# Extra clock-keeping matmuls on the tensor engine around the first attention block and its output projection

A Trainium2 kernel in raw Bass, reviewed for correctness before it was run.

## The reference

~~~python
import math
import jax, jax.numpy as jnp
from jax import lax
import numpy as np
D_MODEL = 1024
BATCH = 1
SEQ = 256
DEPTH = 2
CHUNK = 64
N_A_LAYERS = DEPTH // 2
N_B_LAYERS = DEPTH - N_A_LAYERS
N_DENSE_LAYERS = (DEPTH + 1) // 2
N_MOE_LAYERS = DEPTH // 2
A_QK_DIM = 64
A_V_DIM = 2 * A_QK_DIM
A_HEADS = D_MODEL // (2 * A_QK_DIM)
A_QK_WIDTH = A_HEADS * 2 * A_QK_DIM
A_V_WIDTH = A_HEADS * A_V_DIM
B_HEAD_DIM = 64
B_Q_HEADS = D_MODEL // B_HEAD_DIM
B_KV_HEADS = 4
B_GROUP = B_Q_HEADS // B_KV_HEADS
WINDOW = 128
WINDOW_CHUNKS = WINDOW // CHUNK
BAND = WINDOW_CHUNKS * CHUNK
N_BUCKETS = 32
MAX_DISTANCE = 128
N_BIAS_HEADS = B_Q_HEADS
D_FF = 2816
N_EXPERTS = 8
TOP_K = 2
D_EXPERT = 3584
Q_BLOCK = 128
MOE_BLOCK = 256
ADA_SCALE = 0.5
EPS = 1e-6
NEG_INF = -1e30
kernel_name = "yoco_diffattn_swa_sink_moe_encoder"
def rms_norm(x, g):
    xf = x.astype(jnp.float32)
    y = xf * lax.rsqrt(jnp.mean(xf * xf, axis=-1, keepdims=True) + EPS)
    return (y * g.astype(jnp.float32)).astype(x.dtype)
def modulate(h, shift, scale):
    return h * (1 + scale[:, None, :]) + shift[:, None, :]
def t5_bucket(rel):
    nb = N_BUCKETS // 2
    ret = (rel > 0).astype(np.int32) * nb
    n = np.abs(rel)
    max_exact = nb // 2
    large = max_exact + (np.log(np.maximum(n, 1) / max_exact) / np.log(MAX_DISTANCE / max_exact)
                         * (nb - max_exact)).astype(np.int32)
    large = np.minimum(large, nb - 1)
    return (ret + np.where(n < max_exact, n, large)).astype(np.int32)
def swiglu(h, w_in, w_out):
    g, u = jnp.split(h @ w_in, 2, axis=-1)
    return (jax.nn.silu(g) * u) @ w_out
def diff_attention(h, w_qkv, q_gain, k_gain, lam_vec, subln_gain, w_o, rel_bias, lam_init):
    B, S, _ = h.shape
    qkv = h @ w_qkv
    q = qkv[..., :A_QK_WIDTH].reshape(B, S, A_HEADS, 2, A_QK_DIM)
    k = qkv[..., A_QK_WIDTH:2 * A_QK_WIDTH].reshape(B, S, A_HEADS, 2, A_QK_DIM)
    v = qkv[..., 2 * A_QK_WIDTH:].reshape(B, S, A_HEADS, A_V_DIM)
    q = rms_norm(q, q_gain) * (A_QK_DIM ** -0.5)
    k = rms_norm(k, k_gain)
    lam = (jnp.exp(jnp.sum(lam_vec[0] * lam_vec[1]).astype(jnp.float32))
           - jnp.exp(jnp.sum(lam_vec[2] * lam_vec[3]).astype(jnp.float32)) + lam_init)
    outs = []
    for i in range(S // Q_BLOCK):
        q0, L = i * Q_BLOCK, (i + 1) * Q_BLOCK
        qpos = np.arange(q0, L)
        kpos = np.arange(L)
        mask = jnp.asarray((kpos[None, :] // CHUNK) <= (qpos[:, None] // CHUNK))
        bias = jnp.take(rel_bias, jnp.asarray(t5_bucket(kpos[None, :] - qpos[:, None])), axis=0)
        bias = bias.reshape(Q_BLOCK, L, A_HEADS, 2).transpose(3, 2, 0, 1).astype(jnp.float32)
        logits = jnp.einsum('bqhmd,bkhmd->mbhqk', q[:, q0:L], k[:, :L]).astype(jnp.float32)
        logits = jnp.where(mask, logits + bias[:, None], NEG_INF)
        p = jax.nn.softmax(logits, axis=-1)
        attn = p[0] - lam * p[1]
        outs.append(jnp.einsum('bhqk,bkhe->bqhe', attn.astype(v.dtype), v[:, :L]))
    o = jnp.concatenate(outs, axis=1)
    o = rms_norm(o, subln_gain) * (1.0 - lam_init)
    return o.reshape(B, S, A_V_WIDTH) @ w_o
def shared_window_kv(x, cond, ada_w, ada_b, norm_g, w_kv, k_gain):
    B, S, _ = x.shape
    nC = S // CHUNK
    shift, scale = jnp.split(cond @ ada_w + ada_b, 2, axis=-1)
    h = modulate(rms_norm(x, norm_g), shift, scale)
    k, v = jnp.split(h @ w_kv, 2, axis=-1)
    k = rms_norm(k.reshape(B, nC, CHUNK, B_KV_HEADS, B_HEAD_DIM), k_gain)
    v = v.reshape(B, nC, CHUNK, B_KV_HEADS, B_HEAD_DIM)
    def band(t):
        tp = jnp.concatenate([jnp.zeros_like(t[:, :WINDOW_CHUNKS - 1]), t], axis=1)
        return jnp.concatenate([tp[:, i:i + nC] for i in range(WINDOW_CHUNKS)], axis=2)
    return band(k), band(v)
def window_attention(h, w_q, q_gain, sinks, w_o, k_band, v_band, band_bias, band_mask):
    B, S, _ = h.shape
    nC = S // CHUNK
    q = (h @ w_q).reshape(B, nC, CHUNK, B_KV_HEADS, B_GROUP, B_HEAD_DIM)
    q = rms_norm(q, q_gain) * (B_HEAD_DIM ** -0.5)
    logits = jnp.einsum('bcqhgd,bcjhd->bchgqj', q, k_band).astype(jnp.float32) + band_bias
    logits = jnp.where(band_mask[None, :, None, None, None, :], logits, NEG_INF)
    sink = sinks.astype(jnp.float32).reshape(B_KV_HEADS, B_GROUP, 1, 1)
    m = jnp.maximum(jnp.max(logits, axis=-1, keepdims=True), sink)
    p = jnp.exp(logits - m)
    p = p / (jnp.sum(p, axis=-1, keepdims=True) + jnp.exp(sink - m))
    o = jnp.einsum('bchgqj,bcjhe->bcqhge', p.astype(v_band.dtype), v_band)
    return o.reshape(B, S, B_Q_HEADS * B_HEAD_DIM) @ w_o
def moe_swiglu(h, w_router, b_router, w_in, w_out):
    B, S, D = h.shape
    t = h.reshape(-1, D)
    N = t.shape[0]
    M = N * TOP_K
    logits = (t @ w_router + b_router).astype(jnp.float32)
    top_val, top_idx = lax.top_k(logits, TOP_K)
    wts = jax.nn.softmax(top_val, axis=-1).astype(t.dtype)
    flat_e = top_idx.reshape(-1).astype(jnp.int32)
    flat_tok = jnp.repeat(jnp.arange(N, dtype=jnp.int32), TOP_K)
    flat_w = wts.reshape(-1)
    order = jnp.argsort(flat_e)
    e_sorted = flat_e[order]
    counts = jnp.bincount(flat_e, length=N_EXPERTS)
    padded = ((counts + MOE_BLOCK - 1) // MOE_BLOCK) * MOE_BLOCK
    pad_end = jnp.cumsum(padded)
    pad_start = pad_end - padded
    start = jnp.cumsum(counts) - counts
    dest = pad_start[e_sorted] + jnp.arange(M, dtype=jnp.int32) - start[e_sorted]
    n_blocks = (M + N_EXPERTS * (MOE_BLOCK - 1) + MOE_BLOCK - 1) // MOE_BLOCK
    P = n_blocks * MOE_BLOCK
    buf_tok = jnp.zeros((P,), jnp.int32).at[dest].set(flat_tok[order])
    buf_w = jnp.zeros((P,), t.dtype).at[dest].set(flat_w[order])
    block_start = jnp.arange(n_blocks, dtype=jnp.int32) * MOE_BLOCK
    block_expert = jnp.minimum(jnp.sum(pad_end[None, :] <= block_start[:, None], axis=1),
                               N_EXPERTS - 1)
    x_blocks = t[buf_tok].reshape(n_blocks, MOE_BLOCK, D)
    def expert_block(args):
        xb, e = args
        return swiglu(xb, w_in[e], w_out[e])
    y = lax.map(expert_block, (x_blocks, block_expert)).reshape(P, D)
    out = jnp.zeros_like(t).at[buf_tok].add(y * buf_w[:, None])
    return out.reshape(B, S, D)
def setup_inputs(seed: int = 0) -> dict:
    key = jax.random.key(seed)
    ks = iter(jax.random.split(key, 40))
    D = D_MODEL
    def w(shape, fan_in, scale=1.0):
        return jax.random.normal(next(ks), shape, jnp.float32) * (scale * fan_in ** -0.5)
    def gain(shape):
        return 1.0 + 0.05 * jax.random.normal(next(ks), shape, jnp.float32)
    def small(shape, s):
        return s * jax.random.normal(next(ks), shape, jnp.float32)
    return {
        "x": jax.random.normal(next(ks), (BATCH, SEQ, D), jnp.float32),
        "c": jax.random.normal(next(ks), (BATCH, D), jnp.float32),
        "ada_w": w((DEPTH, D, 6 * D), D, ADA_SCALE),
        "ada_b": small((DEPTH, 6 * D), 0.02),
        "norm_attn": gain((DEPTH, D)),
        "norm_ffn": gain((DEPTH, D)),
        "rel_bias": small((N_BUCKETS, N_BIAS_HEADS), 0.5),
        "a_w_qkv": w((N_A_LAYERS, D, 2 * A_QK_WIDTH + A_V_WIDTH), D),
        "a_q_norm": gain((N_A_LAYERS, A_QK_DIM)),
        "a_k_norm": gain((N_A_LAYERS, A_QK_DIM)),
        "a_lambda": small((N_A_LAYERS, 4, A_QK_DIM), 0.1),
        "a_subln": gain((N_A_LAYERS, A_V_DIM)),
        "a_w_o": w((N_A_LAYERS, A_V_WIDTH, D), A_V_WIDTH),
        "kv_ada_w": w((D, 2 * D), D, ADA_SCALE),
        "kv_ada_b": small((2 * D,), 0.02),
        "kv_norm": gain((D,)),
        "kv_w": w((D, 2 * B_KV_HEADS * B_HEAD_DIM), D),
        "kv_k_norm": gain((B_HEAD_DIM,)),
        "b_w_q": w((N_B_LAYERS, D, B_Q_HEADS * B_HEAD_DIM), D),
        "b_q_norm": gain((N_B_LAYERS, B_HEAD_DIM)),
        "b_sinks": small((N_B_LAYERS, B_Q_HEADS), 0.5),
        "b_w_o": w((N_B_LAYERS, B_Q_HEADS * B_HEAD_DIM, D), B_Q_HEADS * B_HEAD_DIM),
        "ffn_w_in": w((N_DENSE_LAYERS, D, 2 * D_FF), D),
        "ffn_w_out": w((N_DENSE_LAYERS, D_FF, D), D_FF),
        "moe_router_w": w((N_MOE_LAYERS, D, N_EXPERTS), D),
        "moe_router_b": small((N_MOE_LAYERS, N_EXPERTS), 0.01),
        "moe_w_in": w((N_MOE_LAYERS, N_EXPERTS, D, 2 * D_EXPERT), D),
        "moe_w_out": w((N_MOE_LAYERS, N_EXPERTS, D_EXPERT, D), D_EXPERT),
    }
def reference(x, c, ada_w, ada_b, norm_attn, norm_ffn, rel_bias,
              a_w_qkv, a_q_norm, a_k_norm, a_lambda, a_subln, a_w_o,
              kv_ada_w, kv_ada_b, kv_norm, kv_w, kv_k_norm,
              b_w_q, b_q_norm, b_sinks, b_w_o,
              ffn_w_in, ffn_w_out,
              moe_router_w, moe_router_b, moe_w_in, moe_w_out):
    S = x.shape[1]
    nC = S // CHUNK
    cond = jax.nn.silu(c)
    qo = np.arange(CHUNK)
    jo = np.arange(BAND)
    band_rel = jo[None, :] - (WINDOW_CHUNKS - 1) * CHUNK - qo[:, None]
    band_bias = jnp.take(rel_bias, jnp.asarray(t5_bucket(band_rel)), axis=0)
    band_bias = band_bias.transpose(2, 0, 1).reshape(B_KV_HEADS, B_GROUP, CHUNK, BAND)
    band_bias = band_bias.astype(jnp.float32)
    band_mask = jnp.asarray((np.arange(nC)[:, None] - (WINDOW_CHUNKS - 1)
                             + (jo // CHUNK)[None, :]) >= 0)
    k_band = v_band = None
    for l in range(DEPTH):
        mod = cond @ ada_w[l] + ada_b[l]
        sh_a, sc_a, g_a, sh_f, sc_f, g_f = jnp.split(mod, 6, axis=-1)
        h = modulate(rms_norm(x, norm_attn[l]), sh_a, sc_a)
        if l < N_A_LAYERS:
            y = diff_attention(h, a_w_qkv[l], a_q_norm[l], a_k_norm[l], a_lambda[l], a_subln[l],
                               a_w_o[l], rel_bias, 0.8 - 0.6 * math.exp(-0.3 * l))
        else:
            j = l - N_A_LAYERS
            y = window_attention(h, b_w_q[j], b_q_norm[j], b_sinks[j], b_w_o[j],
                                 k_band, v_band, band_bias, band_mask)
        x = x + g_a[:, None, :] * y
        h = modulate(rms_norm(x, norm_ffn[l]), sh_f, sc_f)
        if l % 2 == 0:
            y = swiglu(h, ffn_w_in[l // 2], ffn_w_out[l // 2])
        else:
            y = moe_swiglu(h, moe_router_w[l // 2], moe_router_b[l // 2],
                           moe_w_in[l // 2], moe_w_out[l // 2])
        x = x + g_f[:, None, :] * y
        if l == N_A_LAYERS - 1:
            k_band, v_band = shared_window_kv(x, cond, kv_ada_w, kv_ada_b, kv_norm, kv_w,
                                              kv_k_norm)
    return x
_drawn_inputs = setup_inputs
def setup_inputs(seed=0):
    import zlib
    import numpy as np
    out = dict(_drawn_inputs(seed))
    spreads = {}
    factors = {'norm_attn': 3.619,
     'a_q_norm': 5.012,
     'a_k_norm': 6.124,
     'a_subln': 2.823,
     'kv_ada_b': 4.77,
     'kv_norm': 3.817,
     'kv_k_norm': 7.118,
     'b_q_norm': 8.0,
     'b_sinks': 8.0,
     'moe_router_b': 13.69}
    for name, (base, spread) in spreads.items():
        noise = np.random.default_rng([zlib.crc32(name.encode()), seed]).standard_normal(out[name].shape)
        drawn = base * np.exp(spread * noise) if base else spread * noise
        out[name] = __import__('jax').numpy.asarray(drawn.astype(out[name].dtype))
    for name, factor in factors.items():
        out[name] = (out[name] * factor).astype(out[name].dtype)
    return out
~~~

## The kernel before

This version passed the check below.

Parts that the change does not touch are left out, as marked.

~~~python
import math
from contextlib import ExitStack
from itertools import islice
import concourse.bass as bass
import numpy as np
from concourse import mybir
ALU = mybir.AluOpType
ACT = mybir.ActivationFunctionType
AX = mybir.AxisListType.X
F32 = mybir.dt.float32
F32R = mybir.dt.float32r
I32 = mybir.dt.int32
P = 128
D = 1024
KT = D // P
TB = 2
UNIT = 1024
RAW_SLOTS = 12
SPLIT_SLOTS = 6
ADA_SLOTS = 4
HEADS = 8
NBIAS = 16
D_FF = 2816
FC = 256
FF_STEPS = D_FF // FC
N_EXP = 8
D_EXP = 3584
EC = 512
E_STEPS = D_EXP // EC
EPS = 1e-6
NEG = -1e30
LAM_INIT = 0.8 - 0.6 * math.exp(-0.3 * 0)
SPAN = 3 * P
S_BUFS = 4
TOEP_SLOTS = 2 * (TB * D // SPAN)
U_QKV = 0
U_WO = U_QKV + 3 * KT
U_FF = U_WO + KT
FF_IN = KT // 2
FF_OUT = FC // P
U_KV = U_FF + FF_STEPS * (FF_IN + FF_OUT)
U_BQ = U_KV + KT // 2
U_BO = U_BQ + KT
U_MOE = U_BO + KT
E_IN = KT
E_OUT = EC // P
E_UNITS = E_IN + E_OUT
MOE_STEPS = N_EXP * E_STEPS
U_END = U_MOE + MOE_STEPS * E_UNITS
MOD0 = (0, 1, 2, 3, 4, 6)
MOD1 = (0, 1, 2, 3, 4, 5)
MODKV = (7, 8)
ADA_EARLY = 5
LATE_SLOTS = MODKV + (MOD0[5],) + MOD1
LATE_SHIFT_F, LATE_SCALE_F, LATE_GATE_F = 6, 7, 8
ADA_SHARED = ADA_EARLY + LATE_SHIFT_F + 1
FF_PRODUCTS = (6, 6, 6, 6, 6, 6, 5, 5, 5, 5)
FF_SUMS = {2: 0, 3: 1, 4: 2, 6: 3, 7: 4, 9: 5}
assert sum(FF_PRODUCTS) == (LATE_SHIFT_F + 1) * KT
S_SPARE = {"A": 5, "B": 0}
CST_IDENT, CST_TRI, CST_IOTA, CST_ONES, CST_LOWER = 0, 128, 256, 384, 512
CST_COLS = 512 + N_EXP * N_EXP
RING_ADA = ((U_KV, LATE_SCALE_F), (U_MOE, LATE_GATE_F))
# ... lines 64 to 87 left out
def trunk(nc, t):
    ctx = ExitStack()
    with ctx:
        def sb(name, shape, dtype=F32):
            return ctx.enter_context(nc.sbuf_tensor(name, shape, dtype))
        def sem(name):
            return ctx.enter_context(nc.semaphore(name))
        WRAW = sb("WRAW", [P, RAW_SLOTS, UNIT])
        WHI = sb("WHI", [P, SPLIT_SLOTS, UNIT], F32R)
        WLO = sb("WLO", [P, SPLIT_SLOTS, UNIT], F32R)
        MOD = sb("MOD", [P, 9, D])
        SHR = sb("SHR", [P, 4 * D])
        X = sb("X", [P, TB, D])
        H = sb("H", [P, TB, D])
        HT_HI = sb("HT_HI", [P, KT, TB * P], F32R)
        HT_LO = sb("HT_LO", [P, KT, TB * P], F32R)
        Q = sb("Q", [P, TB, D])
        AT_HI = sb("AT_HI", [P, 512], F32R)
        AT_LO = sb("AT_LO", [P, 512], F32R)
        W4 = sb("W4", [P, D])
        S = sb("S", [P, 2, 2, 256])
        CST = sb("CST", [P, CST_COLS])
# ... lines 110 to 129 left out
        PS = ctx.enter_context(nc.psum_tensor("PS", [P, 8, 512], F32))
        H_ROWS = nc.dram_tensor("h_rows", (TB * P, D), F32)
        Y_ROWS = nc.dram_tensor("y_rows", ((N_EXP - 1) * P, D), F32)
        TOEP = nc.dram_tensor("toep_rows", (NBIAS, P, SPAN), F32)
# ... lines 134 to 137 left out
        ADA = SHR[:, :].rearrange("p (s n) -> p s n", s=ADA_SLOTS)
        BIAS = SHR[:, :].rearrange("p (h k) -> p h k", h=NBIAS)
        GB = S[:, :, :, :].rearrange("p a b k -> p (a b k)")
        K = MOD[:, 7:9, :]
        V = H
        onehot = W4[0:32, 512:512 + SPAN]
        PT = W4[:, :].rearrange("p (n m k) -> p n m k", n=2, m=2)
# ... lines 145 to 153 left out
        FSIL = Q[:, 0, 0:512].rearrange("p (i f) -> p i f", i=TB)
        FACT = Q[:, 0, 512:1024].rearrange("p (i f) -> p i f", i=TB)
        KBT = MOD[:, 7, :].rearrange("p (j k) -> p j k", j=4)
        KV = MOD[:, 8, :].rearrange("p (i n) -> p i n", i=TB)
        KDUP = MOD[:, 6, :].rearrange("p (i j c d) -> p i j c d", i=TB, j=4, c=2)
        SEL = SHR[:, 0:2048].rearrange("p (e i s) -> p e i s", e=N_EXP, i=TB)
        by_expert = W4[0:N_EXP, 512:512 + TB * P]
        SELW = SHR[:, 2048:2304].rearrange("p (i s) -> p i s", i=TB)
        SELT = SHR[:, 2304:2560]
        Y = MOD[:, 2, :]
        EACT = MOD[:, 3, 0:512]
        ESIL = MOD[:, 4, 0:512]
        XG = MOD[:, 6, :]
        SCATTER = (5, 0)
        PICKED = ((MOD[:, 0, :], MOD[:, 1, :]), (MOD[:, 7, :], MOD[:, 8, :]))
        XT_HI = HT_HI[:, 0:4, :].rearrange("p a (b s) -> p (a b) s", b=2)
        XT_LO = HT_LO[:, 0:4, :].rearrange("p a (b s) -> p (a b) s", b=2)
# ... lines 171 to 266 left out
        SMALL = 13
# ... lines 268 to 738 left out
        def _(dve):
            chain = Chain(dve, dve_chain)
            V_ = nc.vector
# ... lines 742 to 1089 left out
                        lo(u, 5, 6)
                    else:
                        lo(u, *range(0, 7))
                    at_lo(s - 1)
                    lo(u, *range(7, 12))
                    act(s)
                def steps(e, before=None):
                    turn = e * E_STEPS
                    step(Units(base, turn, E_UNITS) if not isinstance(e, int) else Units(base + turn * E_UNITS),
                         turn + 1, before)
                    with dve.Fori(1, E_STEPS - 1) as j:
                        step(Units(base, turn + j, E_UNITS), j + (turn + 1))
                def turn_over(e):
                    xt(e + 1)
                    last = e * E_STEPS + (E_STEPS - 1)
                    step(Units(base, last, E_UNITS) if not isinstance(e, int) else Units(base + last * E_UNITS),
                         last + 1)
                base = U_MOE + p * MOE_STEPS * E_UNITS
                xt(0)
                slots()
                lo(Units(base), *range(0 if p else 6, 8))
                base += E_IN
                act(0)
                rows()
                selw()
                steps(0)
                turn_over(0)
                with dve.Fori(1, N_EXP - 1) as e:
                    steps(e, e - 1)
                    turn_over(e)
                e = N_EXP - 1
                turn = e * E_STEPS
                step(Units(base + turn * E_UNITS), turn + 1, e - 1)
                for j in range(1, E_STEPS - 1):
                    step(Units(base + (turn + j) * E_UNITS), turn + j + 1)
                    if j >= 2:
                        add_picked(j - 2)
                assert E_STEPS - 3 == 2 * TB
                lo(Units(base + (MOE_STEPS - 1) * E_UNITS), 0, 1)
                at_lo(MOE_STEPS - 1)
                lo(Units(base + (MOE_STEPS - 1) * E_UNITS), 2, 3)
                dve.wait_ge(w_used, base + (MOE_STEPS - 1) * E_UNITS + E_OUT)
                dve.wait_ge(y_stored, 16 * (N_EXP - 1) * (p + 1))
                dve.wait_ge(x_picked, 2 * TB * (p + 1))
                for half in range(2):
                    cols = slice(half * 512, half * 512 + 512)
                    V_.tensor_tensor(Y[:, cols], PS[:, 3 + half, :], MOD[:, MOD1[5], cols], ALU.mult
                                     ).then_inc((ey_half, ey_ready)[half], 1)
                for half in range(2):
                    cols = slice(half * 512, half * 512 + 512)
                    for i in range(TB):
                        dve.wait_ge(sc_psum, 2 * TB * p + TB * half + i + 1)
                        V_.tensor_tensor(X[:, i, cols], X[:, i, cols], PS[:, SCATTER[i] + half, :], ALU.add
                                         ).then_inc(out_ready, 1)
            over = overflow_flag(dve)
            dve.wait_ge(mod_ready, 4 + 2 * (LATE_GATE_F + 1))
            moe(0)
            with dve.If(over > 0):
                moe(1)
                dve.nop()
        @block.tensor
        def _(pe):
            def mm(out, a, b, start=True, stop=True):
                return nc.tensor.matmul(out, a, b, start=start, stop=stop)
            def split_mm(out, a_hi, a_lo, w_hi_ap, w_lo_ap, start, stop):
                mm(out, a_hi, w_hi_ap, start, False)
                mm(out, a_hi, w_lo_ap, False, False)
                return mm(out, a_lo, w_hi_ap, False, stop)
            def split_ready(u, k):
                pe.wait_ge(w_lo, u.count(k) + 1)
            def project(u, k0, bank, ks=range(KT)):
                for k in ks:
                    split_ready(u, k0 + k)
                    s = u.split(k0 + k)
                    for i in range(TB):
                        rows = slice(i * P, i * P + P)
                        for half in range(2):
                            cols = slice(half * 512, half * 512 + 512)
                            last = split_mm(PS[:, bank + 2 * i + half, :], HT_HI[:, k, rows], HT_LO[:, k, rows],
                                            WHI[:, s, cols], WLO[:, s, cols], k == 0, k == KT - 1)
                    last.then_inc(w_used, 1)
            def ht_transposes(src, ready, counts):
                for i in range(TB):
                    pe.wait_ge(ready, counts[i])
                    for k in range(KT):
                        at = (k % 2) * 256 + i * P
                        last = nc.tensor.transpose(PS[:, k // 2, at:at + P], src[:, i, k * P:(k + 1) * P], ident)
                        if i == TB - 1 and k % 2:
                            last.then_inc(ht_psum, 1)
            def block_transposes(src, first_bank, total):
                for n in range(4):
                    i, hb = n // 2, n % 2
                    for h in range(4):
                        c = hb * 512 + h * P
                        last = nc.tensor.transpose(PS[:, first_bank + n, h * P:(h + 1) * P],
                                                   src[:, i, c:c + P], ident)
                    last.then_inc(total, 1)
            def keep_clock(bank, count):
                for _ in range(count):
                    mm(PS[:, bank, :], HT_HI[:, 0, 0:P], HT_HI[:, 0:2, :].rearrange("p k s -> p (k s)"))
            def attention(a):
                sems = attn[a]
                def logits(n):
                    i, h = n // HEADS, n % HEADS
                    if n >= 2:
                        pe.wait_ge(sems["biased"], n - 1)
                    for m in range(2):
                        rows = slice(m * 64, m * 64 + 64)
                        if a == "A":
                            keys = K[rows, 0:i + 1, h * P:(h + 1) * P]
                        else:
                            keys = KBT[rows, h // 2, 0:(i + 1) * P]
                        last = mm(PS[:, 2 * (n % 2) + m, 0:(i + 1) * P], Q[rows, i, h * P:(h + 1) * P], keys)
                    last.then_inc(sems["logits"], 1)
                def transposes(n):
                    i = n // HEADS
                    if a == "A":
                        pe.wait_ge(sems["probs"], n + 1)
                    else:
                        pe.wait_ge(sems["expd"], 2 * n + 2)
                    if n >= 2:
                        pe.wait_ge(sems["pt_ready"], n - 1)
                    for m in range(1 if a == "A" else 2):
                        for kt in range(i + 1):
                            at = m * 256 + kt * P
                            last = nc.tensor.transpose(PS[:, 4 + n % 2, at:at + P],
                                                       s_buf(a, n)[:, m, kt * P:(kt + 1) * P], ident)
                    last.then_inc(sems["pt_psum"], 1)
                def products(n):
                    i, h = n // HEADS, n % HEADS
                    pe.wait_ge(sems["pt_ready"], n + 1)
                    if n >= 1:
                        pe.wait_ge(sems["o_ready"], n)
                    bank = 6
                    if a == "A":
                        for kt in range(i + 1):
                            last = mm(PS[:, bank, 0:P], PT[:, n % 2, 0, kt * P:(kt + 1) * P],
                                      V[:, kt, h * P:(h + 1) * P], kt == 0, kt == i)
                    else:
                        j = h // 2
                        for m in range(2):
                            for kt in range(i + 1):
                                last = mm(PS[:, bank, m * 64:(m + 1) * 64], PT[:, n % 2, m, kt * P:(kt + 1) * P],
                                          KV[:, kt, 256 + j * 64:256 + (j + 1) * 64], kt == 0, kt == i)
                    last.then_inc(sems["pv"], 1)
                n_all = TB * HEADS
                logits(0)
                logits(1)
                logits(2)
                if a == "A":
                    pe.wait_ge(v_copied, TB)
                for n in range(n_all):
                    if n + 3 < n_all:
                        logits(n + 3)
                    transposes(n)
                    if n:
                        products(n - 1)
                    keep_clock(7, 2)
                products(n_all - 1)
            pe.wait_ge(toep_in, 32)
            for h in range(NBIAS):
                if h >= 4:
                    pe.wait_ge(toep_sbuf, h - 3)
                mm(PS[:, 4 + h % 4, 0:SPAN], relb[:, h:h + 1].broadcast_to([32, P]), onehot).then_inc(toep_mm, 1)
            pe.wait_ge(cst_landed, 16)
            def mod_sums(c, slot, bank):
                pe.wait_ge(ada_used, KT * (c + 1))
                for half in range(2):
                    mm(PS[:, bank + half, :], ones, MOD[:, slot, half * 512:half * 512 + 512]
                       ).then_inc(mod_sum, 1)
            def ada_on_pe(g, bank):
                slot = LATE_SLOTS[RING_ADA[g][1]]
                pe.wait_ge(modb_landed, 64)
                for half in range(2):
                    mm(PS[:, bank + half, :], ones, MOD[:, slot, half * 512:half * 512 + 512], True, False)
                for k in range(KT):
                    place = ring_ada(g * KT + k)
                    raw = place % RAW_SLOTS
                    pe.wait_ge(w_landed[raw], 16 * (place // RAW_SLOTS + 1))
                    for half in range(2):
                        last = mm(PS[:, bank + half, :], condT[:, k:k + 1].broadcast_to([P, P]),
                                  WRAW[:, raw, half * 512:half * 512 + 512], False, k == KT - 1)
                    last.then_inc(ada_pe, 1)
            pe.wait_ge(toep_sbuf, NBIAS)
            mod_sums(0, MOD0[0], 4)
            mod_sums(1, MOD0[1], 6)
            u = Units(U_QKV)
            ht_transposes(H, h_ready, (1, 2))
            pe.wait_ge(ht_lo, 4)
            project(u, 0, 4)
            project(u, KT, 0)
            pe.wait_ge(qk_norm, 2)
            project(u, 2 * KT, 4, range(0, 4))
            pe.wait_ge(qk_norm, 4)
            block_transposes(Q, 0, qkt_psum)
            project(u, 2 * KT, 4, range(4, 6))
            pe.wait_ge(qkt_ready, 4)
            block_transposes(K, 0, qkt_psum)
            project(u, 2 * KT, 4, range(6, KT))
            pe.wait_ge(qkt_ready, 8)
            attention("A")
            mod_sums(2, MOD0[2], 4)
            pe.wait_ge(attn["A"]["o_ready"], TB * HEADS)
            mod_sums(3, MOD0[3], 6)
            ht_transposes(Q, h_ready, (3, 4))
            pe.wait_ge(ht_lo, 8)
            pe.wait_ge(mod_ready, 4)
            project(Units(U_WO), 0, 4)
            mod_sums(4, MOD0[4], 0)
            ht_transposes(H, h_ready, (5, 6))
            pe.wait_ge(ht_lo, 12)
            def f_in(u, k0, ks, first, last):
                for k in ks:
                    split_ready(u, k0 + k)
                    s = u.split(k0 + k)
                    for kt in range(2):
                        cols, kk = slice(kt * 512, kt * 512 + 512), 2 * k + kt
                        for i in range(TB):
                            rows = slice(i * P, i * P + P)
                            x = split_mm(PS[:, i, :], HT_HI[:, kk, rows], HT_LO[:, kk, rows], WHI[:, s, cols],
                                         WLO[:, s, cols], kk == 0, kk == KT - 1)
                    x.then_inc(w_used, 1)
            def f_transposes(n):
                pe.wait_ge(act_ready, n)
                for c in range(2):
                    for i in range(TB):
                        last = nc.tensor.transpose(PS[:, 2, c * 256 + i * P:c * 256 + i * P + P],
                                                   FACT[:, i, c * P:(c + 1) * P], ident)
                last.then_inc(at_psum, 1)
            def f_out(u, k0, c, start, stop):
                split_ready(u, k0)
                s = u.split(k0)
                for i in range(TB):
                    rows = slice(c * 256 + i * P, c * 256 + i * P + P)
                    for half in range(2):
                        cols = slice(half * 512, half * 512 + 512)
                        last = split_mm(PS[:, 4 + 2 * i + half, :], AT_HI[:, rows], AT_LO[:, rows],
                                        WHI[:, s, cols], WLO[:, s, cols], start, stop)
                last.then_inc(w_used, 1)
                return last
            def mod_half(chunk, half):
                if half == 0:
                    pe.wait_ge(ada_used, (ADA_EARLY + chunk + 1) * KT)
                pe.wait_ge(mod_ready, 4 + 2 * chunk + half)
                row = MOD[:, LATE_SLOTS[chunk], half * 512:half * 512 + 512]
                mm(PS[:, 3, :], ones, row).then_inc(mod_sum, 1)
            u = Units(U_FF)
            f_in(u, 0, range(4), True, False)
            first = U_FF + FF_IN
            def f_pair(it):
                u = Units(first + it * RAW_SLOTS)
                for b in range(2):
                    c = FF_SUMS.get(it * 2 + b)
                    pe.wait_ge(act_ready, it * 2 + (b + 1))
                    f_in(u, 6 * b, (0, 1), True, False)
                    f_transposes(it * 2 + (b + 1))
                    f_in(u, 6 * b, (2, 3), True, False)
                    if c is not None:
                        mod_half(c, 0)
                    pe.wait_ge(at_ready, it * 2 + (b + 1))
                    f_out(u, 6 * b + 4, 0, it == 0 and b == 0, False)
                    if c is not None:
                        mod_half(c, 1)
                    f_out(u, 6 * b + 5, 1, False, False)
            for it in range((FF_STEPS - 1) // 2):
                f_pair(it)
            u = Units(U_KV - FF_OUT)
            f_transposes(FF_STEPS)
            pe.wait_ge(at_ready, FF_STEPS)
            f_out(u, 0, 0, False, False)
            f_out(u, 1, 1, False, True)
            pe.wait_ge(mod_ready, 4 + 2 * LATE_SHIFT_F)
            mod_sums(ADA_EARLY + LATE_SHIFT_F, MOD1[3], 2)
            ada_on_pe(0, 0)
            pe.wait_ge(mod_ready, 4 + 2 * (LATE_SCALE_F + 1))
            ht_transposes(H, h_ready, (7, 8))
            pe.wait_ge(ht_lo, 16)
            u = Units(U_KV)
            for k in range(KT // 2):
                split_ready(u, k)
                s = u.split(k)
                for kt in range(2):
                    cols, kk = slice(kt * 512, kt * 512 + 512), 2 * k + kt
                    for i in range(TB):
                        rows = slice(i * P, i * P + P)
                        last = split_mm(PS[:, 4 + i, :], HT_HI[:, kk, rows], HT_LO[:, kk, rows], WHI[:, s, cols],
                                        WLO[:, s, cols], kk == 0, kk == KT - 1)
                last.then_inc(w_used, 1)
            ht_transposes(H, h_ready, (9, 10))
            pe.wait_ge(ht_lo, 20)
            pe.wait_ge(kdup_ready, 4)
            for b in range(2):
                for j in (2 * b, 2 * b + 1):
                    for i in range(TB):
                        at = (j % 2) * 256 + i * P
                        last = nc.tensor.transpose(PS[:, b, at:at + P],
                                                   KDUP[:, i, j, :, :].rearrange("p c d -> p (c d)"), ident)
                last.then_inc(kbt_psum, 1)
            project(Units(U_BQ), 0, 4)
            keep_clock(3, 24)
            pe.wait_ge(qk_norm, 6)
            pe.wait_ge(kbt_ready, 2)
            block_transposes(Q, 0, qkt_psum)
            pe.wait_ge(qkt_ready, 12)
            attention("B")
            ht_transposes(Q, attn["B"]["o_ready"], (HEADS, TB * HEADS))
            pe.wait_ge(ht_lo, 24)
            project(Units(U_BO), 0, 4)
            ada_on_pe(1, 0)
            pe.wait_ge(mod_ready, 4 + 2 * (LATE_GATE_F + 1))
            ht_transposes(H, h_ready, (11, 12))
            pe.wait_ge(ht_lo, 28)
            pe.wait_ge(wr_ready, 1)
            for k in range(KT):
                e = slice(k * N_EXP, (k + 1) * N_EXP)
                last = split_mm(PS[0:N_EXP, 4, 0:TB * P], wr_hi[:, e], wr_lo[:, e], HT_HI[:, k, :], HT_LO[:, k, :],
                                k == 0, k == KT - 1)
            last.then_inc(r_by_expert, 1)
            pe.wait_ge(r_sbuf, 1)
            for i in range(TB):
                last = nc.tensor.transpose(PS[:, 5, i * N_EXP:(i + 1) * N_EXP], by_expert[:, i * P:(i + 1) * P],
                                           ident[0:N_EXP, 0:N_EXP])
            last.then_inc(r_logits, 1)
            pe.wait_ge(mask_ready, 1)
            m0, m1 = rt[:, 2, 0:N_EXP], rt[:, 2, N_EXP:2 * N_EXP]
            mm(PS[:, 6, 0:8], tri, m0)
            mm(PS[:, 6, 8:16], ones, m0, True, False)
            mm(PS[:, 6, 8:16], tri, m1, False, True)
            mm(PS[:, 6, 16:24], ones, m0, True, False)
            mm(PS[:, 6, 16:24], ones, m1, False, True).then_inc(pos_psum, 1)
            def moe(p):
                steps0 = MOE_STEPS * p
                pe.wait_ge(sel_ready, TB * N_EXP * p + TB)
                def gather_first():
                    for k in range(KT):
                        out = PS[:, 5 + k // 4, (k % 4) * P:(k % 4) * P + P]
                        for i in range(TB):
                            last = mm(out, H[:, i, k * P:(k + 1) * P], SEL[:, 0, i, :], i == 0, i == 1)
                    last.then_inc(g_psum, 1)
                def slots():
                    pe.wait_ge(sel_ready, TB * N_EXP * (p + 1))
                    for e in range(N_EXP):
                        for i in range(TB):
                            last = mm(PS[:, 7, e:e + 1], SEL[:, e, i, :], tokid[:, i:i + 1], i == 0, i == 1)
                    last.then_inc(slots_psum, 1)
                def gather(e):
                    pe.wait_ge(xg_landed, e * 16 + 16 * (N_EXP - 1) * p)
                    for k in range(KT):
                        last = nc.tensor.transpose(PS[:, 5 + k // 4, (k % 4) * P:(k % 4) * P + P],
                                                   XG[:, k * P:(k + 1) * P], ident)
                    last.then_inc(g_psum, 1)
                def e_in(u, ks):
                    for k in ks:
                        split_ready(u, k)
                        s = u.split(k)
                        start, stop = k == 0, k == KT - 1
                        gate, up = slice(0, 512), slice(512, 1024)
                        xh, xl = XT_HI[:, k, :], XT_LO[:, k, :]
                        mm(PS[:, 0, :], xh, WHI[:, s, gate], start, False)
                        mm(PS[:, 0, :], xh, WLO[:, s, gate], False, False)
                        mm(PS[:, 1, :], xh, WHI[:, s, up], start, False)
                        mm(PS[:, 1, :], xh, WLO[:, s, up], False, False)
                        mm(PS[:, 0, :], xl, WHI[:, s, gate], False, stop)
                        last = mm(PS[:, 1, :], xl, WHI[:, s, up], False, stop)
                        last.then_inc(w_used, 1)
                def e_transposes(s):
                    pe.wait_ge(e_act, s + (steps0 + 1))
                    for c in range(4):
                        last = nc.tensor.transpose(PS[:, 2, c * P:(c + 1) * P], EACT[:, c * P:(c + 1) * P], ident)
                    last.then_inc(e_at_psum, 1)
                def e_out(u, k0, s, start, stop):
                    pe.wait_ge(e_at, s + (steps0 + 1))
                    for c in range(4):
                        split_ready(u, k0 + c)
                        slot, rows = u.split(k0 + c), slice(c * P, (c + 1) * P)
                        for half in range(2):
                            cols = slice(half * 512, half * 512 + 512)
                            last = split_mm(PS[:, 3 + half, :], AT_HI[:, rows], AT_LO[:, rows],
                                            WHI[:, slot, cols], WLO[:, slot, cols],
                                            start and c == 0, stop and c == 3)
                        last.then_inc(w_used, 1)
                def step(u, s, start, stop, e=None):
                    pe.wait_ge(e_act, s + steps0)
                    e_in(u, range(0, 4))
                    e_transposes(s - 1)
                    e_in(u, range(4, 8))
                    if start:
                        pe.wait_ge(ey_ready, e + (N_EXP * p + 1))
                    e_out(u, 8, s - 1, start, stop)
                base = U_MOE + p * MOE_STEPS * E_UNITS
                gather_first()
                slots()
                pe.wait_ge(xt_ready, N_EXP * p + 1)
                e_in(Units(base), range(0, 8))
                base += E_IN
                def expert(e):
                    if not (isinstance(e, int) and e == N_EXP - 1):
                        gather(e + 1)
                    turn = e * E_STEPS
                    u = Units(base, turn, E_UNITS) if not isinstance(e, int) else Units(base + turn * E_UNITS)
                    step(u, turn + 1, True, False, e)
                    if isinstance(e, int):
                        pe.wait_ge(selw_ready, TB * (p + 1))
                        for i in range(TB):
                            last = nc.tensor.transpose(PS[:, 7, i * P:(i + 1) * P], SELW[:, i, :], ident)
                        last.then_inc(selt_psum, 1)
                    with pe.Fori(1, E_STEPS - 1) as j:
                        step(Units(base, turn + j, E_UNITS), j + (turn + 1), False, False)
                with pe.Fori(0, N_EXP - 1) as e:
                    expert(e)
# ... lines 1500 to 1518 left out
_INS = ["x", "c", "ada_w", "ada_b", "norm_attn", "norm_ffn", "rel_bias", "a_w_qkv", "a_q_norm", "a_k_norm",
# ... lines 1520 to 1542 left out
def kernel(**inputs):
# ... lines 1544 to 1549 left out
    for name, value in data.items():
        a = np.ascontiguousarray(value)
        arrays[f"in_{name}"] = a
        t[name] = nc.dram_tensor(f"in_{name}", a.shape, mybir.dt.from_np(a.dtype), kind="ExternalInput").ap()
    t["out"] = nc.dram_tensor("out_x", inputs["x"].shape, F32, kind="ExternalOutput").ap()
# ... lines 1555 to 1558 left out
~~~

## The change

The tensor engine's clock drops when the array sits idle, so the kernel already runs spare matmuls through `keep_clock` inside attention and before the second layer's query transposes. This change adds three more bursts: 24 before `attention("A")`, 24 before the transposes of the attention output, and 44 before the transposes that feed the dense FFN. Each burst multiplies the resident `HT_HI` tile into a PSUM bank and discards the result. The real matmuls after each wait should then start at the full clock.

~~~diff
--- before.py
+++ after.py
@@ -1286,17 +1286,20 @@
             pe.wait_ge(qkt_ready, 4)
             block_transposes(K, 0, qkt_psum)
             project(u, 2 * KT, 4, range(6, KT))
             pe.wait_ge(qkt_ready, 8)
+            keep_clock(7, 24)
             attention("A")
             mod_sums(2, MOD0[2], 4)
             pe.wait_ge(attn["A"]["o_ready"], TB * HEADS)
             mod_sums(3, MOD0[3], 6)
+            keep_clock(0, 24)
             ht_transposes(Q, h_ready, (3, 4))
             pe.wait_ge(ht_lo, 8)
             pe.wait_ge(mod_ready, 4)
             project(Units(U_WO), 0, 4)
             mod_sums(4, MOD0[4], 0)
+            keep_clock(3, 44)
             ht_transposes(H, h_ready, (5, 6))
             pe.wait_ge(ht_lo, 12)
             def f_in(u, k0, ks, first, last):
                 for k in ks:
~~~

## The check

The check is the build for the chip, then a run in the instruction-level simulator with its race detector on. The run must end, and the outputs must be finite and agree with the reference within bounds. The ways it can end:

A. it passes
B. a data race: two accesses to the same memory (SBUF, PSUM or DRAM) that nothing orders, a PSUM bank conflict among them
C. a semaphore race: a wait that different increments can meet, or an increment or clear that is not ordered with a wait and can change what the wait sees
D. deadlock or hang: instructions wait on each other for ever, whether the build finds the cycle, the simulator stops, or the run times out
E. NaN or inf turns up in an output or on the way
F. wrong values: finite, but they differ from the reference by more than the check allows
G. a read of memory that was never written or still holds another tile's data, or an access out of bounds
H. the build refuses the kernel: no space, an operand or instruction that the hardware rules do not allow, or a check of the builder such as low-precision accumulation
I. the chip stops the program with an error

## The review, before the run

The change touches only the tensor engine's program. It adds no semaphore, SBUF write or shape. Each `keep_clock(bank, count)` call adds reads of `HT_HI[:, 0:2, :]` and `start=True` overwrites of a whole bank on all 128 partitions. Two questions decide each site: who still needs the bank, and who may be writing `HT_HI`.

**HT_HI reads, all sites.** Up to and around these three sites, `HT_HI` is refilled only from banks 0-3 after an `ht_transposes` call raises `ht_psum`. Each new burst precedes the next such call in tensor-engine order. It also follows an `ht_lo` wait (4 for the first two bursts, 8 for the third), so the tile is written and stable. The existing `keep_clock(7, 2)` in attention A already reads it. Safe.

**Site 3, `keep_clock(3, 44)`.** The last user of bank 3 is `ht_transposes(Q, h_ready, (3, 4))`, with k = 6 and 7. Its drain is covered by `pe.wait_ge(ht_lo, 8)`, four banks per round over two rounds, taking the low-part copy to be the last reader. `project(Units(U_WO), 0, 4)` uses banks 4-7 and `mod_sums(4, MOD0[4], 0)` uses banks 0 and 1. Nothing awaits bank 3 until the next transposes. Safe.

**Site 2, `keep_clock(0, 24)`.** Logits use banks `2 * (n % 2) + m`, so bank 0 was last written for n = 14. The wait `pe.wait_ge(attn["A"]["o_ready"], TB * HEADS)` comes after all 16 heads are finished, and so after that logits read. The two `mod_sums` use banks 4-7. The following transposes overwrite bank 0 anyway. Safe.

**Site 1, `keep_clock(7, 24)` before `attention("A")`.** This is the place to distrust. The V projection is `project(u, 2 * KT, 4, ...)`, which writes `PS[:, bank + 2 * i + half, :]`. With bank = 4, i = 1 and half = 1, that is bank 7: V for tokens 128-255, columns 512-1023. The final pieces, k = 6 and 7, are issued immediately before this point. After them the tensor engine does only `pe.wait_ge(qkt_ready, 8)`.

That semaphore counts the drains of the transposed Q and K blocks: four from `block_transposes(Q, 0, qkt_psum)` and four from `block_transposes(K, 0, qkt_psum)`. Those blocks sit in banks 0-3. The K transposes are issued before the last two V chunks, so the count of 8 can be reached while V is still accumulating. It says nothing about draining banks 4-7.

The guard for V is `pe.wait_ge(v_copied, TB)`. It stands inside `attention`, after `logits(0)`, `logits(1)` and `logits(2)`, which touch only banks 0-3. The old code therefore left banks 4-7 alone until V was in SBUF. Its own `keep_clock(7, 2)` comes after that wait.

The new burst runs ahead of it. Its first matmul has start=True and overwrites all 512 columns of bank 7. Tensor-engine order puts it right after the last V matmul, while the copier can begin only once that last matmul has raised `w_used`. The copy of `PS[:, 7, :]` and 24 overwrites are then unordered. The Trainium skill's PSUM page says a matmul write and another engine's read on the same bank and quadrant collide rather than being arbitrated. If the copy loses, V's second row block gets `HT_HI` products in its last 512 columns, which are heads 4-7.

One escape exists: the copying code is not shown, and an engine that copied V before its last `qkt_ready` increment would close the gap. That order would hold back the first logits for the V copy and make the `v_copied` wait redundant, so it is unlikely. A burst in banks 0-3, which are free once `qkt_ready` is 8, would have been safe.

**Counts.** `keep_clock` increments nothing, so `w_used`, `ht_psum`, `qkt_psum` and `mod_sum` totals are unchanged. No deadlock or semaphore race arises. Shapes are 128x128 by 128x512 in an operand form already used, so the build accepts them.

Chances: A 9%, B 83%, C 1%, D 1%, E 1%, F 3%, G 1%, H 0.5%, I 0.5%.

Forecast: B

## The result

The version failed with a data race.

~~~text
PsumBankConflict: PSUM bank conflict (core 0): Activation READ(PS) and the earlier PE WRITE(PS) both use PSUM bank 7, partitions 0-31, and nothing orders them: the earlier instruction is PE instruction #375 and engine Activation is only synchronized with PE instructions through #356. Two engines may not access one 2048-byte PSUM bank within the same 32-partition quadrant at the same time, reads included and whether or not their bytes overlap (here partitions 0-127 on PE and 0-127 on Activation): the bank is one single-ported RAM per partition and the hardware does not arbitrate. On trn2 the NEFF runs to completion and NRT reports TRAINIUM_NC_ERROR_TYPE_PSUM_COLLISION (NRT_EXEC_COMPLETED_WITH_ERR, code 1004), a colliding read can return corrupted data and a colliding Activation or DVE write is mostly dropped; measured for every pairing of a PE write, an Activation read or write and a DVE read or write in one block, clean across quadrants and across banks. Order the two with a semaphore wait, or put them on different banks. (neuron-cc's scheduler fences such pairs, in a pass concourse does not run; Tile serializes the accesses to each PSUM bank.)
Prior Instruction I-6270 :  PE Matmult out=[dt.float32@PS_set+3584:[[4096, 128], [1, 512]]] in=[dt.float32r@HT_HI_set:[[2048, 128], [1, 512]], dt.float32r@HT_HI_set:[[2048, 128], [1, 128]]] start_tensor_calc=True stop_tensor_calc=True tile_size=(128, 128) tile_position=(0, 0) 
Current Instruction I-1760 : ACT Activation out=[dt.float32@H_set+1024:[[2048, 128], [1, 1024]]] in=[dt.float32@PS_set+3072:[[4096, 128], [1, 1024]], 0, 1, 0] func=ActivationFunctionType.Copy  update:S[v_copied]++1
~~~

## The repair

A later version passed the same check. Against the failing version:

~~~diff
--- before.py
+++ after.py
@@ -1281,19 +1281,19 @@
             pe.wait_ge(qk_norm, 2)
             project(u, 2 * KT, 4, range(0, 4))
             pe.wait_ge(qk_norm, 4)
             block_transposes(Q, 0, qkt_psum)
             project(u, 2 * KT, 4, range(4, 6))
             pe.wait_ge(qkt_ready, 4)
             block_transposes(K, 0, qkt_psum)
             project(u, 2 * KT, 4, range(6, KT))
             pe.wait_ge(qkt_ready, 8)
-            keep_clock(7, 24)
+            keep_clock(3, 24)
             attention("A")
             mod_sums(2, MOD0[2], 4)
             pe.wait_ge(attn["A"]["o_ready"], TB * HEADS)
             mod_sums(3, MOD0[3], 6)
             keep_clock(0, 24)
             ht_transposes(Q, h_ready, (3, 4))
             pe.wait_ge(ht_lo, 8)
             pe.wait_ge(mod_ready, 4)
             project(Units(U_WO), 0, 4)
~~~

## Why

**The fault.** The line is `keep_clock(7, 24)`, placed between `pe.wait_ge(qkt_ready, 8)` and `attention("A")`. Each of its matmuls uses the default `start=True` and overwrites all 512 columns of bank 7 on 128 partitions.

Bank 7 still holds live data there. The V projection is `project(u, 2 * KT, 4, ...)`, which writes `PS[:, bank + 2 * i + half, :]`. For i = 1 and half = 1 the bank is 4 + 2 + 1 = 7. Its last pieces come from `project(u, 2 * KT, 4, range(6, KT))`, two lines before the burst.

**The two accesses in the message.** A row of `PS` is 8 × 512 = 4096 elements. The Activation reads 1024 elements from `PS_set+3072`, and 3072 / 512 = 6, so it reads banks 6 and 7. It writes from `H_set+1024`. Since `V = H` and a row block is D = 1024 wide, this is `V[:, 1, :]`, the copy of V for tokens 128-255. It carries `update:S[v_copied]++1`.

The matmul writes 512 elements at `PS_set+3584`, and 3584 / 512 = 7. Both its inputs are `HT_HI`, the operands of `keep_clock`. It must belong to the new burst. The old `keep_clock(7, 2)` lies behind `pe.wait_ge(v_copied, TB)` with TB = 2, and the copy in the message is one of the increments to `v_copied`.

**Why nothing orders them.** The only wait between the last V matmul and the burst is `pe.wait_ge(qkt_ready, 8)`. It follows `block_transposes(Q, 0, qkt_psum)` and `block_transposes(K, 0, qkt_psum)`, which use banks 0-3. Holding the burst behind those drains does not hold it behind the V copy.

In the other direction, `keep_clock` increments no semaphore, so the burst gives the copy nothing of its own to wait on. The tool says the same: the matmul is PE instruction #375, and the Activation is synchronized only through #356. The version before was sound because the tensor engine wrote nothing to bank 7 between the V projection and `pe.wait_ge(v_copied, TB)`. The three `logits` calls ahead of that wait use banks 0-3.

**The repair.** One line changes: `keep_clock(7, 24)` becomes `keep_clock(3, 24)`. Bank 3 was last written by the fourth group of `block_transposes(K, 0, qkt_psum)`. The wait for `qkt_ready` at 8, directly above, stands for the drain of all eight groups.

The next real use of bank 3 is `logits(1)`, where 2 * (1 % 2) + 1 = 3. It follows the burst in tensor-engine order and overwrites with `start=True`. Its readers are released by an increment attached to that later matmul.

This is a cure, not a silenced check. The write no longer falls on V's bank, and the tensor engine again leaves bank 7 alone until `v_copied` reaches 2. The number of spare matmuls is unchanged.

The other two bursts, `keep_clock(0, 24)` and `keep_clock(3, 44)`, stand unchanged in the version that passed, so they have no part in the fault.

**What is not settled.** The failing run stopped at the conflict, so it does not show whether V was in fact corrupted. The wait in front of the V copy lies in omitted lines. Putting `pe.wait_ge(v_copied, TB)` ahead of the original burst should also order the two, at the price of holding back the first logits (not run). Neither run shows whether the bursts save time.

## On a chip

Yes, it can do harm: the Trainium skill's PSUM page reports that a TensorE write and a ScalarE read on one bank and quadrant at once end in a PSUM collision, status 1004, with wrong data read. By the code, spare products written to bank 7 before the copy reads it would also replace V for tokens 128-255 in heads 4-7, with no collision needed. Whether the two overlap in time on a chip was not run.

## The review in hindsight

The forecast was right, and the review named the line, the bank and the missing order. The deciding step was to compute which bank V's last block occupies, "With bank = 4, i = 1 and half = 1, that is bank 7", and then to ask what `qkt_ready` counts: "It says nothing about draining banks 4-7." It also noticed that the existing `keep_clock(7, 2)` stands after the `v_copied` wait.

The one open escape, a copier that took V before its last `qkt_ready` increment, was stated and weighed; the run closed it. The proposed remedy, a burst in banks 0-3, is what the passing version did.

One small slip: "all 16 heads" should be 16 turns, eight heads over two row blocks. It does not affect the argument.

## What to carry to other kernels

A matmul whose result is thrown away is still a PSUM write: before adding one, find the bank's last real writer and the semaphore that says its reader has finished. A wait standing just above may cover other banks, so check which drains it counts. An existing call on the same bank is evidence for its own place in the program, behind its own waits, and not for another place.
